# A change to a kernel

A Trainium2 kernel in raw Bass. Each change is traced through the code before it is run; then its result is given, and at the end why.

## The inputs

From the reference program:

~~~python
D_MODEL = 1024
BATCH = 1
SEQ = 512
DEPTH = 2
GLA_HEADS = 4
GLA_DK = 64
GLA_DV = 128
GLA_GATE_RANK = 16
GLA_GATE_TAU = 16.0
GLA_CHUNK = 64
ATT_HEADS = 8
ATT_HD = 64
DILATED_BRANCHES = ((128, 1), (512, 4), (2048, 16))
GLA_QK_W = GLA_HEADS * GLA_DK
GLA_V_W = GLA_HEADS * GLA_DV
ATT_W = ATT_HEADS * ATT_HD
AB_IN_W = 2 * GLA_QK_W + 2 * GLA_V_W + GLA_GATE_RANK + 3 * ATT_W
AB_OUT_W = GLA_V_W + ATT_W
D_RNN = 1024
RNN_BLOCKS = 8
RNN_BLOCK_W = D_RNN // RNN_BLOCKS
CONV_W = 4
LRU_C = 8.0
PEER_HEADS = 8
PEER_NKEYS = 128
PEER_EXPERTS = PEER_NKEYS * PEER_NKEYS
PEER_DQ = 256
PEER_TOPK = 16
PEER_BLOCK = 128
NORM_EPS = 1e-6
N_EVEN = (DEPTH + 1) // 2
N_ODD = DEPTH // 2
kernel_name = "hybrid_gla_dilated_rglru_peer"
_drawn_inputs = setup_inputs
def setup_inputs(seed: int = 0) -> dict:
    key = jax.random.key(seed)
    ks = jax.random.split(key, 24)
    nrm = jax.random.normal
    D = D_MODEL
    lru_u = jax.random.uniform(ks[14], (N_ODD, D_RNN), minval=0.9, maxval=0.999)
    lru_a = lru_u ** (1.0 / LRU_C)
    return {
        "x": nrm(ks[0], (BATCH, SEQ, D), jnp.float32),
        "mix_norm": 1.0 + 0.02 * nrm(ks[1], (DEPTH, D)),
        "ffn_norm": 1.0 + 0.02 * nrm(ks[2], (DEPTH, D)),
        "ab_w_in": nrm(ks[3], (N_EVEN, D, AB_IN_W)) * D ** -0.5,
        "gla_w_alpha": nrm(ks[4], (N_EVEN, GLA_GATE_RANK, GLA_QK_W)) * GLA_GATE_RANK ** -0.5,
        "gla_b_alpha": 0.1 * nrm(ks[5], (N_EVEN, GLA_QK_W)),
        "gla_head_gain": 1.0 + 0.02 * nrm(ks[6], (N_EVEN, GLA_V_W)),
        "ab_w_out": nrm(ks[7], (N_EVEN, AB_OUT_W, D)) * AB_OUT_W ** -0.5,
        "c_w_in": nrm(ks[8], (N_ODD, D, 2 * D_RNN)) * D ** -0.5,
        "c_conv_w": nrm(ks[9], (N_ODD, CONV_W, D_RNN)) * CONV_W ** -0.5,
        "c_conv_b": 0.02 * nrm(ks[10], (N_ODD, D_RNN)),
        "c_w_rgate": nrm(ks[11], (N_ODD, RNN_BLOCKS, RNN_BLOCK_W, RNN_BLOCK_W)) * RNN_BLOCK_W ** -0.5,
        "c_b_rgate": 0.02 * nrm(ks[12], (N_ODD, D_RNN)),
        "c_w_igate": nrm(ks[13], (N_ODD, RNN_BLOCKS, RNN_BLOCK_W, RNN_BLOCK_W)) * RNN_BLOCK_W ** -0.5,
        "c_b_igate": 0.02 * nrm(ks[15], (N_ODD, D_RNN)),
        "c_lambda": jnp.log(lru_a) - jnp.log1p(-lru_a),
        "c_w_out": nrm(ks[16], (N_ODD, D_RNN, D)) * D_RNN ** -0.5,
        "peer_w_query": nrm(ks[17], (DEPTH, D, PEER_HEADS * PEER_DQ)) * D ** -0.5,
        "peer_sub_keys": nrm(ks[18], (DEPTH, PEER_HEADS, 2, PEER_NKEYS, PEER_DQ // 2)) * (PEER_DQ // 2) ** -0.5,
        "peer_u": nrm(ks[19], (DEPTH, PEER_EXPERTS, D)) * D ** -0.5,
        "peer_v": nrm(ks[20], (DEPTH, PEER_EXPERTS, D)) * (PEER_HEADS * PEER_TOPK) ** -0.5,
        "final_norm": 1.0 + 0.02 * nrm(ks[21], (D,)),
    }
def setup_inputs(seed=0):
    import zlib
    import numpy as np
    out = dict(_drawn_inputs(seed))
    spreads = {}
    factors = {'ffn_norm': 6.536,
     'gla_b_alpha': 2.842,
     'gla_head_gain': 5.704,
     'c_b_rgate': 64.0,
     'c_b_igate': 39.407,
     'final_norm': 7.54}
    for name, (base, spread) in spreads.items():
        noise = np.random.default_rng([zlib.crc32(name.encode()), seed]).standard_normal(out[name].shape)
        drawn = base * np.exp(spread * noise) if base else spread * noise
        out[name] = __import__('jax').numpy.asarray(drawn.astype(out[name].dtype))
    for name, factor in factors.items():
        out[name] = (out[name] * factor).astype(out[name].dtype)
    return out
~~~

## The kernel

This version passes the check below. Parts that the changes do not touch are left out, as marked.

~~~python
import math
from contextlib import ExitStack
import numpy as np
import concourse.bass as bass
from concourse import mybir
F32 = mybir.dt.float32
I32 = mybir.dt.int32
U32 = mybir.dt.uint32
ALU = mybir.AluOpType
ACT = mybir.ActivationFunctionType
AX = mybir.AxisListType
P = 128
D = 1024
KD = D // P
T = 512
NT = T // P
EPS = 1e-6
BC = 256
GH, GDK, GDV, GRANK, GCHUNK = 4, 64, 128, 16, 64
GPAIRS = GH * GDK // P
GV_W = GH * GDV
GATE_TAU = 16.0
AH, AHD = 8, 64
BRANCHES = ((128, 1), (512, 4), (2048, 16))
RT = D // P
# ... lines 26 to 33 left out
NEG = -3.0e38
# ... lines 35 to 50 left out
    def at(self, name, place, shape, dt=F32):
# ... lines 52 to 60 left out
HALF = T // 2
# ... lines 62 to 74 left out
class Choice:
    PAIRS = PH // 2
    def __init__(self, nc, s, consts, scores, room):
# ... lines 78 to 80 left out
        self.at = room.sb("cand_at", [P, NCAND])
# ... lines 82 to 93 left out
        self.den = room.sb("den", [P, PH])
# ... lines 95 to 103 left out
    def best_of(self, dve, lists):
        nc, low, high = self.nc, slice(0, 8), slice(8, 16)
# ... lines 106 to 108 left out
        for values, copy, best, _ in lists:
            last = nc.vector.match_replace(copy, best[:, low], values, NEG)
        for values, copy, best, at in lists:
# ... lines 112 to 116 left out
        for _, copy, best, at in lists:
# ... lines 118 to 123 left out
    def candidates(self, dve, g, ks=range(2)):
        nc, n, of = self.nc, len(ks), slice(ks[0], ks[-1] + 1)
        halves, own = slice(4 * g + 2 * ks[0], 4 * g + 2 * ks[-1] + 2), self.topf[:, 2 * ks[0]:2 * ks[-1] + 2]
# ... lines 127 to 129 left out
        self.link(dve, nc.vector.tensor_scalar(tf[:, :, 0], tf[:, :, 0], float(NKEYS), None, ALU.mult))
        for src, dst in ((tv, self.cv), (tf, self.ci)):
            for a0, na, nb, at in CAND:
                out = dst[:, of, at:at + na * nb].rearrange("p h (a b) -> p h a b", a=na)
                one = src[:, :, 0, a0:a0 + na].unsqueeze(3).to_broadcast([P, n, na, nb])
                two = src[:, :, 1, 0:nb].unsqueeze(2).to_broadcast([P, n, na, nb])
                last = nc.vector.tensor_tensor(out, one, two, ALU.add)
        self.link(dve, last)
    def greatest(self, dve, g, ks=range(2)):
        of = slice(ks[0], ks[-1] + 1)
# ... lines 140 to 142 left out
        at = self.at[:].unsqueeze(1).to_broadcast([P, PK, NCAND])
# ... lines 144 to 152 left out
    def numbers(self, dve, p, g, ks=range(2)):
        nc = self.nc
        for k in ks:
            last = nc.vector.tensor_reduce(self.idf[:, k * PK:(k + 1) * PK], self.pick[k][:], AX.X, ALU.add)
        self.link(dve, last)
        slots, heads = slice((2 * g + ks[0]) * PK, (2 * g + ks[-1] + 1) * PK), slice(2 * g, 2 * g + 2)
# ... lines 159 to 170 left out
    def gates(self, dve, p, g):
        nc, heads = self.nc, slice(2 * g, 2 * g + 2)
        dve.wait_ge(self.exped, p * self.PAIRS + g + 1)
        self.link(dve, nc.vector.tensor_reduce(self.den[:, heads], self.best[:, heads], AX.X, ALU.add))
        self.link(dve, nc.vector.reciprocal(self.den[:, heads], self.den[:, heads]))
        nc.vector.tensor_tensor(self.gate[:, p % 2, 2 * g * PK:(2 * g + 2) * PK].rearrange("p (h k) -> p h k", h=2), self.best[:, heads],
                                self.den[:, heads].unsqueeze(2).to_broadcast([P, 2, PK]), ALU.mult).then_inc(self.gated, 1)
# ... lines 178 to 191 left out
class Experts:
    def __init__(self, nc, s, choice, A, consts, bank, resid, scale, gain_rows, ring, room):
        self.nc, self.choice, self.ones, self.ps, self.resid, self.scale = nc, choice, consts["diagonal"], bank, resid, scale
# ... lines 195 to 217 left out
    def row_inputs(self, dve, p):
# ... lines 219 to 222 left out
        self.nc.vector.scalar_tensor_tensor(self.ps[:, 6:8], self.resid[:, c].rearrange("p (a d) -> p a d", a=2), self.scale(p),
                                            self.gain[p // NT].rearrange("p (a d) -> p a d", a=2), ALU.mult, ALU.mult).then_inc(self.x_there, 1)
        dve.wait_ge(self.x_there, p + 1)
    def dot(self, dve, p, k):
# ... lines 227 to 229 left out
        self.nc.vector.tensor_tensor_reduce(out=row, in0=row, in1=self.ps[:, 6:8], scale=1.0, scalar=0.0, op0=ALU.mult, op1=ALU.add,
                                            accum_out=self.hid[:, k:k + 1]).then_inc(self.dotted, 1)
# ... lines 232 to 234 left out
    def place(self, act, p, k):
# ... lines 236 to 240 left out
        self.nc.scalar.activation(weight, weight, ACT.Copy, scale=self.choice.gate[:, p % 2, k:k + 1]).then_inc(self.weighed, 1)
# ... lines 242 to 244 left out
        self.nc.scalar.activation(self.diagonal[:, n % DIAGS], self.ones[:], ACT.Copy, scale=weight).then_inc(self.placed, 1)
    def add(self, dve, p):
# ... lines 247 to 251 left out
    def add_columns(self, p, a):
        cols = slice(a * T, (a + 1) * T)
        for r in range(2):
            rows = self.resid[r * SIDE:(r + 1) * SIDE, p % NT, cols]
            last = self.nc.vector.tensor_tensor(rows, self.ps[a * SIDE:(a + 1) * SIDE, 4 + r], rows, ALU.add)
# ... lines 257 to 263 left out
    def sum_rows(self, pe, p, k):
# ... lines 265 to 268 left out
        for a in range(2):
            for r in range(2):
                rows = slice(r * SIDE, (r + 1) * SIDE)
                last = self.nc.tensor.matmul(self.ps[a * SIDE:(a + 1) * SIDE, 4 + r], self.diagonal[rows, n % DIAGS],
                                             self.ring[n % self.bufs][rows, D + a * T:D + (a + 1) * T], start=k == 0, stop=k == HK - 1)
# ... lines 274 to 276 left out
class Weights:
    def __init__(self, nc, s, bufs, bank):
        self.nc, self.bufs, self.ps = nc, bufs, bank
# ... lines 280 to 287 left out
    def product(self, pe, b, xT, by_row, pieces=range(PIECES)):
        nc = self.nc
        w = self.bufs[b % self.count].rearrange("p (k c) -> p k c", k=KD)
        for n in pieces:
            a, d = divmod(n, KD)
            out, cols = self.ps[:, b % 2, a * HALF:(a + 1) * HALF], slice(a * P, (a + 1) * P)
# ... lines 294 to 305 left out
class Norms:
    def __init__(self, nc, s, resid, gains, ident, bank):
        self.nc, self.resid, self.gains, self.ident, self.ps = nc, resid, gains, ident, bank
        self.ss, self.ms, self.root, self.rs = (s.sb(f"n_{x}", [P, 8, 2]) for x in ("ss", "ms", "root", "rs"))
        self.squared, self.mean, self.rooted, self.scaled, self.normed, self.turned, self.x_there = (
            s.sem(f"n_{x}") for x in ("squared", "mean", "rooted", "scaled", "normed", "turned", "x_there"))
    def squares(self, act, n, rows, t):
        c = 2 * (n // 2 % 2) + t
        self.nc.scalar.activation(rows[:, t], self.resid[:, c], ACT.Square, accum_out=self.ss[:, n, t:t + 1]).then_inc(self.squared, 1)
    def rows_scaled(self, act, n, rows):
        act.wait_ge(self.scaled, n + 1)
        for t in range(2):
            c = 2 * (n // 2 % 2) + t
            self.nc.scalar.activation(rows[:, t], self.resid[:, c], ACT.Copy, scale=self.rs[:, n, t:t + 1]).then_inc(self.normed, 1)
# ... lines 320 to 322 left out
    def gain(self, act, n, xT, d, b):
        act.wait_ge(self.turned, 4 * n + d // 2 + 1)
        self.nc.scalar.activation(xT[:, d], self.ps[:, b, (d % 2) * HALF:(d % 2 + 1) * HALF], ACT.Copy,
                                  scale=self.gains[:, 2 * (n % 2) + n // 4, d:d + 1]).then_inc(self.x_there, 1)
# ... lines 327 to 329 left out
    def mean_dve(self, dve, n):
        dve.wait_ge(self.squared, 2 * n + 2)
        self.nc.vector.tensor_scalar(self.ms[:, n], self.ss[:, n], 1.0 / D, EPS, ALU.mult, ALU.add).then_inc(self.mean, 1)
    def scale_dve(self, dve, n):
        dve.wait_ge(self.rooted, n + 1)
        self.nc.vector.reciprocal(self.rs[:, n], self.root[:, n]).then_inc(self.scaled, 1)
    def turn(self, pe, n, rows):
        for t in range(2):
            pe.wait_ge(self.normed, n + t + 1)
            for d in range(KD):
                at = (d % 2) * HALF + t * P
                last = self.nc.tensor.transpose(self.ps[:, d // 2, at:at + P], rows[:, t, d * P:(d + 1) * P], self.ident[:])
                if t == 1 and d % 2 == 1:
                    last.then_inc(self.turned, 1)
    def turn_sums(self, pe, n, i):
        if i >= 2:
            pe.wait_ge(self.x_there, KD * n + 2 * (i - 1))
        for d in (2 * i, 2 * i + 1):
            for t in range(2):
                at = (d % 2) * HALF + t * P
                last = self.nc.tensor.transpose(self.ps[:, 2 + i % 2, at:at + P], self.resid[:, 2 * (n // 2 % 2) + t, d * P:(d + 1) * P], self.ident[:])
        last.then_inc(self.turned, 1)
class Tail:
    def __init__(self, nc, s, A, layer, out_blocks, firsts, weights, norms, bank, resid, scores, keys, q, rows, xT, choice):
        self.nc, self.layer, self.firsts, self.w, self.norms, self.ps, self.resid = nc, layer, firsts, weights, norms, bank, resid
# ... lines 355 to 379 left out
    def act_scores(self, act, hf, i):
# ... lines 381 to 386 left out
        for t in range(2):
            last = self.nc.scalar.activation(self.scores[:, 2 * hf + t, 2 * i:2 * i + 2].rearrange("p o c -> p (o c)"),
                                             self.ps[:, 2 + m % 2, t * 2 * NKEYS:(t + 1) * 2 * NKEYS], ACT.Copy,
                                             scale=self.norms.rs[:, self.n(hf), t:t + 1])
        last.then_inc(self.s_taken, 1)
    def out_dve(self, dve, hf, i):
# ... lines 393 to 395 left out
        self.nc.vector.tensor_tensor(out, self.w.result(b), out, ALU.add).then_inc(self.w.taken, 1)
# ... lines 397 to 433 left out
class First:
# ... lines 435 to 440 left out
    def __init__(self, nc, s, A, weights, norms, bank, resid, ident, place, own, rows):
        self.nc, self.A, self.w, self.norms, self.ps, self.resid, self.ident = nc, A, weights, norms, bank, resid, ident
        self.mixed = rows, own("mixed", 0, [P, 2, D])[0]
        self.xT = place("xT0", 0, [P, KD, HALF])
        self.qk = place("gla_qk", 2048, [P, 2 * GPAIRS, HALF])
        self.gv = place("gla_v", 3072, [P, 2, GV_W])
        self.gg = place("gla_gate", 4096, [P, 2, GV_W])
        self.glr = place("gate_rank", 5120, [P, HALF])
        self.aq = place("att_q", 5376, [P, AH // 2, HALF])
        self.ak = place("att_k", 6400, [P, AH // 2, T])
        self.av = place("att_v", 8448, [P, NT, AH * AHD])
# ... lines 452 to 456 left out
        self.head_gain = place("head_gain", 15872, [P, GV_W])
# ... lines 458 to 463 left out
        self.sg = own("gla_sg", 2048, [P, 2, GV_W])
        self.keN = own("gla_k_rows", 3584, [P, 2, M, P])
        self.sq = own("gla_sq", 2048, [P, 2, GV_W])
        self.sc, self.pr, self.pT, self.bias = (own(f"att_{x}", 1024 * k, [P, 2, T])[1] for k, x in enumerate(("s", "p", "pT", "bias")))
        self.mixT = own("mixT", 0, [P, KD, HALF])
        self.ss, self.root = s.sb("gla_ss", [P, 2, GH]), s.sb("gla_root", [P, 2, GH])
        self.mx, self.nb, self.den, self.rden = (s.sb(f"att_{x}", [P, 2 * 2 * AH]) for x in ("mx", "nb", "den", "rden"))
        names = ("consts ranked glr z_done zb absd ed lnd scand expd ended eke_d ke_there k_turned rows_there dec_there a_done masked kv_done "
                 "states o_done o_taken silu ssd rooted gla_done chain bias0 bias1 qk_done biased neg prob p_turned kept av_done recip av_taken "
                 "m_turned m_there").split()
        (self.consts, self.ranked, self.glr_there, self.z_done, self.zb, self.absd, self.ed, self.lnd, self.scand, self.expd, self.ended, self.eke_d,
         self.ke_there, self.k_turned, self.rows_there, self.dec_there, self.a_done, self.masked, self.kv_done, self.states, self.o_done,
         self.o_taken, self.silu, self.ssd, self.rooted, self.gla_done, self.chain, self.bias0, self.bias1, self.qk_done, self.biased, self.neg,
         self.prob, self.p_turned, self.kept, self.av_done, self.recip, self.av_taken, self.m_turned, self.m_there) = (
             s.sem(f"m_{x}") for x in names)
        self.bias_in = (self.bias0, self.bias1)
# ... lines 480 to 496 left out
    def sp_bias(self, sp, g, h):
        if g and h == 0:
            sp.wait_ge(self.gla_done, g + 1)
        if h >= 2:
            sp.wait_ge(self.biased, g * 2 * AH + 2 * (h - 2) + 2)
        sp.dma_start(self.bias[:, h % 2], self.A["att_bias"][h]).then_inc(self.bias_in[h % 2], 16)
# ... lines 503 to 520 left out
    def gla_scores_pe(self, pe, g, t):
# ... lines 522 to 525 left out
        for h in range(GH):
            m, r = h // 2, slice(GDK * (h % 2), GDK * (h % 2) + GDK)
# ... lines 528 to 530 left out
    def gla_turn_pe(self, pe, g):
# ... lines 532 to 534 left out
        for m in range(GPAIRS):
            for t in range(2):
                at = (m * 2 + t) * P
                last = self.nc.tensor.transpose(self.ps[:, self.T_BANK[g], at:at + P], self.ke[g][:, m, t * P:(t + 1) * P], self.ident[:])
        last.then_inc(self.k_turned, 1)
    def gla_kv_pe(self, pe, g):
        pe.wait_ge(self.rows_there, g + 1)
        pe.wait_ge(self.w.taken, self.until(g, 9))
        for c in range(4 - g):
            r, t = slice(GCHUNK * (c % 2), GCHUNK * (c % 2) + GCHUNK), c // 2
# ... lines 545 to 551 left out
    def gla_out_pe(self, pe, g, t):
        if t == 0:
            pe.wait_ge(self.states, g + 1)
        pe.wait_ge(self.masked, 2 * g + t + 1)
        if t:
            pe.wait_ge(self.o_taken, 2 * g + t)
        for h in range(GH):
            m, hh = h // 2, h % 2
            r, cols, o = slice(GDK * hh, GDK * hh + GDK), slice(m * GDV, (m + 1) * GDV), self.O_BANK[g][hh]
            last = self.nc.tensor.matmul(self.ps[:, o, cols], self.att[:, t, h], self.gv[:, t, h * GDV:(h + 1) * GDV], start=True, stop=False)
            for c in (2 * t, 2 * t + 1):
                half = GCHUNK * (c % 2)
                last = self.nc.tensor.matmul(self.ps[half:half + GCHUNK, o, cols], self.qd[g][r, m, c * GCHUNK:(c + 1) * GCHUNK],
                                             self.state[r, m, c], start=False, stop=True)
        last.then_inc(self.o_done, 1)
    def unit(self, g, u):
        return u // 2, u % 2, 2 * g + u % 2, g * 2 * AH + u
    def raw(self, g, x, t):
# ... lines 570 to 608 stand in the diff
            if d == 0:
                pe.wait_ge(self.gla_done, g + 1)
            for t in range(2):
                at = (d % 2) * HALF + t * P
                last = self.nc.tensor.transpose(self.ps[:, d // 2, at:at + P], self.mixed[g][:, t, d * P:(d + 1) * P], self.ident[:])
            if d % 2 == 1:
                last.then_inc(self.m_turned, 1)
    def out_wait_pe(self, pe, g):
        pe.wait_ge(self.m_there, 4 * (g + 1))
    def in_act(self, act, g, i):
        b = self.FIRST[g] + i
        act.wait_ge(self.w.used, b + 1)
        kind = self.kind(g, i)
        heads, cols = slice(2 * (kind // 3), 2 * (kind // 3) + 2), slice((kind % 2) * HALF, (kind % 2 + 1) * HALF)
        dst = (self.aq[:, heads] if kind in (0, 3) else self.ak[:, heads, g * HALF:(g + 1) * HALF] if kind in (1, 4) else
               self.av[:, 2 * g:2 * g + 2, cols] if kind in (2, 5) else self.qk[:, 2 * (kind - 6):2 * (kind - 6) + 2] if kind < 8 else
               self.gv[:, :, cols] if kind < 10 else self.gg[:, :, cols])
        self.nc.scalar.activation(dst, self.w.result(b), ACT.Copy).then_inc(self.w.taken, 1)
# ... lines 627 to 629 left out
    def gla_logs_act(self, act, g):
# ... lines 631 to 634 left out
        nc.scalar.activation(self.ln[g][:], self.e[g][:], ACT.Exp, scale=-1.0).then_inc(self.ed, 1)
        act.wait_ge(self.ed, g + 1)
        nc.scalar.activation(self.e[g][:], self.ln[g][:], ACT.Ln, bias=1.0).then_inc(self.lnd, 1)
    def gla_decays_act(self, act, g):
        nc = self.nc
        act.wait_ge(self.scand, GPAIRS * (g + 1))
        nc.scalar.activation(self.e[g][:], self.b[g][:], ACT.Exp, scale=1.0 / GATE_TAU).then_inc(self.expd, 1)
        nc.scalar.activation(self.ln[g][:], self.b[g][:], ACT.Exp, scale=-1.0 / GATE_TAU).then_inc(self.expd, 1)
        act.wait_ge(self.ended, g + 1)
        nc.scalar.activation(self.zt[g][:], self.zt[g][:], ACT.Exp, scale=1.0 / GATE_TAU).then_inc(self.eke_d, 1)
# ... lines 645 to 648 left out
    def gla_silu_act(self, act, g, c):
        act.wait_ge(self.ssd, g + 1)
        act.wait_ge(self.w.taken, self.until(g, 10 + c))
        cols = slice(c * BC, (c + 1) * BC)
        self.nc.scalar.activation(self.sg[g][:, :, cols], self.gg[:, :, cols], ACT.Sigmoid).then_inc(self.silu, 1)
    def gla_out_act(self, act, g, t):
        act.wait_ge(self.o_done, 2 * g + t + 1)
        o = self.mixed[g][:, t, 0:GV_W].rearrange("p (m a v) -> p a m v", a=2, v=GDV)
# ... lines 657 to 663 left out
    def att_exp_act(self, act, g, u):
        nc = self.nc
        h, tl, t, x = self.unit(g, u)
        w = (t + 1) * P
        act.wait_ge(self.neg, x + 1)
        if u >= 2:
            act.wait_ge(self.p_turned, x - 1)
        nc.scalar.activation(self.pr[:, x % 2, 0:w], self.sc[:, x % 2, 0:w], ACT.Exp, bias=self.nb[:, x:x + 1], scale=float(AHD) ** -0.5,
                             accum_out=self.den[:, x:x + 1]).then_inc(self.prob, 1)
    def att_keep_act(self, act, g, u):
        nc = self.nc
        h, tl, t, x = self.unit(g, u)
        w = (t + 1) * P
        act.wait_ge(self.p_turned, x + 1)
        if u >= 2:
            act.wait_ge(self.av_done, x - 1)
        nc.scalar.activation(self.pT[:, x % 2, 0:w], self.turned(g, x, t), ACT.Copy).then_inc(self.kept, 1)
# ... lines 681 to 688 left out
    def gla_z_dve(self, dve, g):
        nc = self.nc
        dve.wait_ge(self.z_done, g + 1)
        for m in range(GPAIRS):
            last = nc.vector.tensor_scalar(self.zt[g][:, m], self.ps[:, self.Z_BANK[g], m * HALF:(m + 1) * HALF], self.b_alpha[:, m:m + 1], None,
                                           ALU.add)
# ... lines 695 to 697 left out
    def gla_scan_dve(self, dve, g):
# ... lines 699 to 701 left out
        for m in range(GPAIRS):
            nc.vector.tensor_tensor_scan(b[:, m], self.scan_mask[:], self.ln[g][:, m], 0.0, ALU.mult, ALU.add).then_inc(self.scand, 1)
# ... lines 704 to 707 left out
    def gla_keys_dve(self, dve, g):
# ... lines 709 to 711 left out
        nc.vector.scalar_tensor_tensor(self.qd[g][:], self.qk[:, 0:M], float(GDK) ** -0.5, self.e[g][:], ALU.mult, ALU.mult)
# ... lines 713 to 720 left out
    def gla_states_dve(self, dve, g):
# ... lines 722 to 724 left out
        for c in range(chunks):
            for m in range(GPAIRS):
                at = m * HALF + c // 2 * GDV
                new, end = self.ps[:, self.KV_BANK[g][c % 2], at:at + GDV], (c + 1) * GCHUNK - 1
                last = nc.vector.scalar_tensor_tensor(self.state[:, m, c + 1], self.state[:, m, c], self.e[g][:, m, end:end + 1], new,
                                                      ALU.mult, ALU.add)
# ... lines 731 to 733 left out
    def gla_squares_dve(self, dve, g):
        nc, o = self.nc, self.mixed[g][:, :, 0:GV_W]
        dve.wait_ge(self.o_taken, 2 * g + 2)
        self.link(dve, nc.vector.tensor_tensor(self.sq[g][:], o, o, ALU.mult))
        self.link(dve, nc.vector.tensor_reduce(self.ss[:], self.sq[g][:].rearrange("p t (h v) -> p t h v", v=GDV), AX.X, ALU.add))
        nc.vector.tensor_scalar(self.ss[:], self.ss[:], 1.0 / GDV, EPS, ALU.mult, ALU.add).then_inc(self.ssd, 1)
    def gla_gated_dve(self, dve, g, c):
        dve.wait_ge(self.silu, 2 * g + c + 1)
        cols = slice(c * BC, (c + 1) * BC)
        o, sg = self.mixed[g][:, :, cols], self.sg[g][:, :, cols]
        self.link(dve, self.nc.vector.tensor_tensor(sg, sg, self.gg[:, :, cols], ALU.mult))
        last = self.nc.vector.tensor_tensor(o, o, sg, ALU.mult)
        if c:
            last.then_inc(self.gla_done, 1)
    def gla_scale_dve(self, dve, g):
        nc = self.nc
        dve.wait_ge(self.rooted, g + 1)
        self.link(dve, nc.vector.reciprocal(self.root[:], self.root[:]))
        for t in range(2):
            of = self.mixed[g][:, t, 0:GV_W].rearrange("p (h v) -> p h v", v=GDV)
            last = nc.vector.tensor_tensor(of, of, self.root[:, t].unsqueeze(2).to_broadcast([P, GH, GDV]), ALU.mult)
# ... lines 755 to 783 stand in the diff
    def __init__(self, nc, s, A, weights, norms, tail, bank, xT, xb, gb, xc, ig, av, rows, wr, wi, experts):
        self.nc, self.A, self.w, self.norms, self.tail, self.ps, self.xT, self.xb, self.gb, self.xc = nc, A, weights, norms, tail, bank, xT, xb, gb, xc
        self.ig, self.av, self.rg, self.rows, self.wr, self.wi, self.experts = ig, av, gb, rows, wr, wi, experts
        self.cw, self.vec, self.sp8 = s.sb("conv_w", [P, RT, CONV]), s.sb("vec", [P, 4, RT]), s.sb("sp8", [P, 8, RT])
        self.hc = s.sb("h_carry", [P, RT])
        self.hx = s.sb("h_first", [P, RT])
        self.mid = bank[:, 2:4].rearrange("p b (a t) -> p (b a) t", a=2)
        (self.loaded, self.chain, self.conved, self.carried, self.g_done, self.gated, self.exps, self.lam_abs, self.lam_exp, self.sp_there,
         self.q_there, self.q_rooted, self.y_there, self.a_squared, self.bent, self.mid_read) = (s.sem(f"rec_{x}") for x in (
             "loaded", "chain", "conved", "carried", "g_done", "gated", "exps", "lam_abs", "lam_exp", "sp_there", "q_there", "q_rooted", "y_there",
             "a_squared", "bent", "mid_read"))
        self.links = 0
    LOADED = 7 * 16
    def link(self, dve, ins):
        self.links += 1
        ins.then_inc(self.chain, 1)
        dve.wait_ge(self.chain, self.links)
    def sp_constants(self, sp):
        A = self.A
# ... lines 803 to 808 left out
    def softplus_act(self, act):
# ... lines 810 to 813 left out
        nc.scalar.activation(self.sp8[:, 1], self.sp8[:, 0], ACT.Exp, scale=-1.0).then_inc(self.lam_exp, 1)
# ... lines 815 to 832 left out
    def gate_act(self, act, hf, g):
        nc = self.nc
        act.wait_ge(self.g_done, hf * RT + g + 1)
        nc.scalar.activation(self.rg[hf][:, g], self.ps[:, 2 + g % 2, 0:HALF], ACT.Sigmoid, bias=self.vec[:, 1, g:g + 1])
        nc.scalar.activation(self.ig[hf][:, g], self.ps[:, 2 + g % 2, HALF:], ACT.Sigmoid, bias=self.vec[:, 2, g:g + 1]).then_inc(self.gated, 1)
    def decays_act(self, act, hf):
# ... lines 839 to 841 left out
        for g in range(RT):
            nc.scalar.activation(self.av[:, g], self.rg[hf][:, g], ACT.Exp, scale=self.sp8[:, 6, g:g + 1]).then_inc(self.exps, 1)
# ... lines 844 to 846 left out
        nc.scalar.activation(self.xb[:, :, CONV - 1:], self.av[:], ACT.Square).then_inc(self.a_squared, 1)
    def tangents_act(self, act, hf, h):
# ... lines 849 to 851 left out
        for g in range(M):
            self.nc.scalar.activation(self.mid[:, g], self.rg[hf][:, M * h + g], ACT.Tanh, scale=self.sp8[:, 7, M * h + g:M * h + g + 1]).then_inc(self.bent, 1)
# ... lines 854 to 857 left out
    def conv_dve(self, dve, hf, h, k):
        nc, x, cw, M = self.nc, self.xb, self.cw, RT // 2
        last = CONV - 1
# ... lines 861 to 868 left out
        for g in range(M * h, M * h + M):
            mid, tap, part = self.mid[:, g - M * h], x[:, g, last - k:last - k + HALF], cw[:, g, last - k:CONV - k]
            if k == 0:
                ins = nc.vector.tensor_scalar(mid, tap, part, self.vec[:, 0, g:g + 1], ALU.mult, ALU.add)
            elif k < 3:
                ins = nc.vector.scalar_tensor_tensor(mid, tap, part, mid, ALU.mult, ALU.add)
            else:
                nc.vector.scalar_tensor_tensor(self.xc[:, g], tap, part, mid, ALU.mult, ALU.add).then_inc(self.conved, 1)
# ... lines 877 to 881 left out
    def bend_dve(self, dve, hf, h):
        nc, M, x = self.nc, RT // 2, 2 * hf + h
        g = slice(M * h, M * h + M)
# ... lines 885 to 887 left out
        nc.vector.scalar_tensor_tensor(q, q, 1.0, self.mid, ALU.add, ALU.mult).then_inc(self.q_there, 1)
# ... lines 889 to 894 left out
    def scan_dve(self, dve, hf):
        nc = self.nc
        dve.wait_ge(self.mid_read, 2 * hf + 2)
        if hf:
            self.link(dve, nc.vector.tensor_tensor(self.hx[:], self.av[:, :, 0], self.hc[:], ALU.mult))
            self.link(dve, nc.vector.tensor_tensor(self.xc[:, :, 0], self.xc[:, :, 0], self.hx[:], ALU.add))
        for g in range(RT):
            ins = nc.vector.tensor_tensor_scan(self.ig[hf][:, g], self.av[:, g], self.xc[:, g], 0.0, ALU.mult, ALU.add)
# ... lines 903 to 905 left out
    def y_dve(self, dve, hf):
        dve.wait_ge(self.w.taken, self.FIRST[hf] + self.IN)
        self.nc.vector.tensor_tensor(self.av[:], self.gb[hf][:], self.ig[hf][:], ALU.mult).then_inc(self.y_there, 1)
    def softplus_dve(self, dve):
# ... lines 910 to 912 left out
        self.link(dve, nc.vector.tensor_scalar(tmp, e, 2.0, None, ALU.add))
        self.link(dve, nc.vector.reciprocal(tmp, tmp))
        self.link(dve, nc.vector.tensor_tensor(z, e, tmp, ALU.mult))
        self.link(dve, nc.vector.tensor_tensor(z2, z, z, ALU.mult))
        self.link(dve, nc.vector.tensor_scalar(acc, z2, 1.0 / 17, 1.0 / 15, ALU.mult, ALU.add))
        for k in (13, 11, 9, 7, 5, 3, 1):
            self.link(dve, nc.vector.tensor_tensor(acc, acc, z2, ALU.mult))
            self.link(dve, nc.vector.tensor_scalar(acc, acc, 1.0 / k, None, ALU.add))
# ... lines 921 to 923 left out
        self.link(dve, nc.vector.tensor_tensor(acc, acc, tmp, ALU.add))
# ... lines 925 to 949 left out
class Final:
# ... lines 951 to 957 left out
    def sp(self, sp):
# ... lines 959 to 961 left out
        for a in range(2):
            sp.wait_ge(self.there, NT + a)
            sp.dma_start(self.out[:, NT - 1, a * T:(a + 1) * T], self.rows[:, NT - 1, a * T:(a + 1) * T]).then_inc(self.stored, 16)
# ... lines 965 to 970 left out
    def last_squares_act(self, act):
        for a in range(2):
            act.wait_ge(self.experts.half_added, a + 1)
            cols = slice(a * T, (a + 1) * T)
            self.nc.scalar.activation(self.rows[:, NT - 1, cols], self.resid[:, NT - 1, cols], ACT.Square, scale=float(D) ** -0.5,
                                      accum_out=self.halves[:, a:a + 1]).then_inc(self.squared, 1)
    def last_mean_dve(self, dve):
        dve.wait_ge(self.squared, NT + 1)
        self.nc.vector.scalar_tensor_tensor(self.ms[:, NT - 1:NT], self.halves[:, 0:1], EPS, self.halves[:, 1:2], ALU.add,
                                            ALU.add).then_inc(self.mean, 1)
    def last_dve(self, dve):
        nc, c = self.nc, NT - 1
        dve.wait_ge(self.rooted, NT)
        nc.vector.reciprocal(self.rs[:, c:c + 1], self.root[:, c:c + 1]).then_inc(self.scaled, 1)
        dve.wait_ge(self.scaled, NT)
        for a in range(2):
            cols = slice(a * T, (a + 1) * T)
            nc.vector.scalar_tensor_tensor(self.rows[:, c, cols], self.resid[:, c, cols], self.rs[:, c:c + 1], self.gain[:, cols], ALU.mult,
                                           ALU.mult).then_inc(self.there, 1)
    def squares_act(self, act, c):
        act.wait_ge(self.experts.added, NT + c + 1)
        self.nc.scalar.activation(self.rows[:, c], self.resid[:, c], ACT.Square, accum_out=self.ss[:, c:c + 1]).then_inc(self.squared, 1)
# ... lines 993 to 995 left out
    def mean_dve(self, dve, c):
        dve.wait_ge(self.squared, c + 1)
        self.nc.vector.tensor_scalar(self.ms[:, c:c + 1], self.ss[:, c:c + 1], 1.0 / D, EPS, ALU.mult, ALU.add).then_inc(self.mean, 1)
    def dve(self, dve, c):
        nc = self.nc
        dve.wait_ge(self.rooted, c + 1)
        nc.vector.reciprocal(self.rs[:, c:c + 1], self.root[:, c:c + 1]).then_inc(self.scaled, 1)
# ... lines 1003 to 1011 left out
ATT_AT = 4
# ... lines 1013 to 1021 left out
def trunk(nc, A, out):
    with Scope(nc, "main") as s:
        resid = s.sb("resid", [P, NT, D])
        gains = s.sb("gains", [P, 4, KD])
        ident = s.sb("ident", [P, P])
        iota = s.sb("iota", [P, P])
        diagonal = s.sb("ones", [P, SIDE])
        consts = {"ident": ident, "iota": iota, "diagonal": diagonal}
        bank = s.ps("bank", [P, 8, T])
# ... lines 1031 to 1040 left out
        norms = Norms(nc, s, resid, gains, ident, bank)
        ring = room.sb("ring", [P, BUFS, 2 * D])
        mix0 = First(nc, s, A, weights, norms, bank, resid, ident, place, own, ring[:, 0].rearrange("p (t d) -> p t d", t=2))
# ... lines 1044 to 1047 left out
        xT, av = place("xT1", 4128, [P, KD, HALF]), place("a_gate", 6176, [P, RT, HALF])
# ... lines 1049 to 1053 left out
        scale = lambda p: norms.rs[:, p // 2 * 2 + 1, p % 2:p % 2 + 1]
        experts = Experts(nc, s, choice, A, consts, bank, resid, scale, gain_rows, [ring[:, k] for k in range(BUFS)], room)
        mix1 = Recurrent(nc, s, A, weights, norms, tail1, bank, xT, xb, own("gate_x", 0, [P, RT, HALF]), xc, own("i_gate", 2048, [P, RT, HALF]),
                         av, rows1, wr, wi, experts)
# ... lines 1058 to 1063 left out
        def _(sp):
# ... lines 1065 to 1067 left out
            sp.dma_start(ident[:], A["ident"]).then_inc(loaded[0], 16)
# ... lines 1069 to 1077 left out
            for g in range(2):
# ... lines 1079 to 1086 left out
                for h in range(heads, AH):
# ... lines 1088 to 1107 left out
        def _(act):
# ... lines 1109 to 1116 left out
            for n in range(mix0.IN * weights.PIECES):
# ... lines 1118 to 1132 left out
                if n % 6 == 5 and 0 <= n // 6 - 8 < 2 * AH:
                    mix0.att_exp_act(act, 0, n // 6 - 8)
                if n % 6 == 3 and 0 <= n // 6 - 9 < 2 * AH:
                    mix0.att_keep_act(act, 0, n // 6 - 9)
# ... lines 1137 to 1153 left out
            for p in range(2 * NT):
                hf = 0 if p < NT else 1
                for k in range(HK):
# ... lines 1157 to 1170 left out
                            if k == ends(p, 0, i - 4) + 7:
                                tail0.act_scores(act, 0, i)
                        if k == 46:
                            mix0.rank_act(act, 1)
                        if k == 50:
                            mix0.gla_logs_act(act, 1)
                        if k == 57:
                            mix0.gla_decays_act(act, 1)
                        if k == 70:
                            mix0.gla_rows_act(act, 1)
                        if k in (78, 82):
                            mix0.gla_out_act(act, 1, (k - 78) // 4)
                        if k == 86:
                            mix0.gla_silu_act(act, 1, 0)
                            mix0.gla_silu_act(act, 1, 1)
                        if k == 88:
                            mix0.gla_root_act(act, 1)
                    for i in range(mix0.IN):
# ... lines 1189 to 1199 stand in the diff
                        tail, half = tails[p]
                        for i in range(4):
                            if k == ends(p, OUT_AT[p], i) + (7 if p == 1 else 9):
                                tail.act_gains(act, half, i)
                        if k == ASK_AT[p] + 2:
                            tail.act_squares(act, half)
                        if k == ASK_AT[p] + 6:
                            norms.root_mean(act, tail.n(half))
                        for i in range(PH):
                            if k == ends(p, ASK_AT[p], i) + (3 if p == 1 else 4):
                                tail.act_q(act, half, i)
                            if k == ends(p, ASK_AT[p], i) + (7 if p == 1 else 8):
                                tail.act_scores(act, half, i)
                    if p in (2, 4):
                        if k == 4:
                            mix1.act_squares(act, hf)
                        if k == 5 and p == 2:
                            mix1.softplus_act(act)
# ... lines 1218 to 1245 left out
        def _(dve):
# ... lines 1247 to 1253 left out
            for u in range(2 * AH + 2):
                mix0.att_dve(dve, 0, u)
# ... lines 1256 to 1280 left out
            for p in range(2 * NT):
# ... lines 1282 to 1284 left out
                for k in range(HK):
                    experts.dot(dve, p, k)
                    if p and k == 1:
                        experts.add(dve, p - 1)
# ... lines 1289 to 1298 left out
                    if p == 0:
# ... lines 1300 to 1308 left out
                            choice.picked(dve)
                        if k in (19, 36, 51):
                            choice.numbers(dve, 0, k // 17)
                        if k in (23, 40, 54):
                            choice.gates(dve, 0, k // 18)
                        if k == 49:
                            mix0.gla_z_dve(dve, 1)
                        if k == 53:
                            mix0.gla_scan_dve(dve, 1)
                        if k == 60:
                            mix0.gla_keys_dve(dve, 1)
                        if k in (63, 67):
                            mix0.gla_mask_dve(dve, 1, (k - 63) // 4)
                        if k == 74:
                            mix0.gla_states_dve(dve, 1)
                        if k == 85:
                            mix0.gla_squares_dve(dve, 1)
                        if k == 90:
                            mix0.gla_scale_dve(dve, 1)
# ... lines 1328 to 1336 stand in the diff
                            if k == ends(p, OUT_AT[p], i) + (3 if p == 1 else 5):
                                tail.out_dve(dve, half, i)
                        if k == ASK_AT[p] + 4:
                            norms.mean_dve(dve, tail.n(half))
                        if k == ASK_AT[p] + 8:
                            norms.scale_dve(dve, tail.n(half))
                    if p in (2, 4):
                        if k == 6:
                            norms.mean_dve(dve, p + 2)
                        if k == 8:
                            norms.scale_dve(dve, p + 2)
                        if k == 12 and p == 2:
                            mix1.softplus_dve(dve)
                        if k in (36, 38, 40, 42):
                            mix1.conv_dve(dve, hf, 0, (k - 36) // 2)
                        if k in (50, 52, 54, 56):
                            mix1.conv_dve(dve, hf, 1, (k - 50) // 2)
                        if k in (84, 94):
                            mix1.bend_dve(dve, hf, k // 94)
# ... lines 1356 to 1370 left out
        def _(pe):
            pe.wait_ge(loaded[0], 32)
            mix0.turn_pe(pe, 0)
            for n in range(mix0.IN * weights.PIECES):
# ... lines 1375 to 1379 left out
                if n % 6 == 2 and 0 <= n // 6 - 8 < 2 * AH + 2:
                    mix0.att_pe(pe, 0, n // 6 - 8)
# ... lines 1382 to 1402 left out
            for p in range(2 * NT):
                hf = 0 if p < NT else 1
                for k in range(HK):
                    experts.sum_rows(pe, p, k)
                    if p == 0:
                        if k == 0:
                            pe.wait_ge(norms.x_there, KD * 3)
                        for x in paced(p, k, 0, 4 * weights.PIECES):
                            tail0.pe_query_piece(pe, 0, 4 * weights.PIECES + x)
                        if k == 35:
                            tail0.pe_scores(pe, 0, PH - 1)
                        for x in paced(p, k, IN_AT, mix0.IN * weights.PIECES):
                            mix0.in_piece(pe, 1, x)
                        if k == 42:
                            pe.wait_ge(tail0.s_taken, PH)
                            mix0.rank_pe(pe, 1)
                        if k == 45:
                            mix0.z_pe(pe, 1)
                        if k in (59, 63):
                            mix0.gla_scores_pe(pe, 1, (k - 59) // 4)
                        if k == 66:
                            mix0.gla_turn_pe(pe, 1)
                        if k == 70:
                            mix0.gla_kv_pe(pe, 1)
# ... lines 1427 to 1435 stand in the diff
                            mix0.out_wait_pe(pe, 1)
                    if p in tails:
                        tail, half = tails[p]
                        if k == 4 and p > 1:
                            pe.wait_ge(mix1.y_there, half + 1)
                            pe.wait_ge(mix1.gated, (half + 1) * RT)
                        for x in paced(p, k, OUT_AT[p], 4 * weights.PIECES):
                            tail.pe_out_piece(pe, half, x, av if p > 1 else mix0.mixT[1])
                        for i in range(4):
                            if k == ends(p, OUT_AT[p], i) + (3 if p == 1 else 4):
                                tail.pe_turn(pe, half, i)
                        for x in paced(p, k, ASK_AT[p], PH * weights.PIECES):
                            tail.pe_query_piece(pe, half, x)
                        if k == ends(p, ASK_AT[p], PH - 1) + (3 if p == 1 else 4):
                            tail.pe_scores(pe, half, PH - 1)
                    if p in (2, 4):
                        if k == 8:
                            mix1.turn_pe(pe, hf)
# ... lines 1454 to 1461 left out
def kernel(**inputs):
# ... lines 1463 to 1468 left out
    def columns(v):
        return np.ascontiguousarray(v.reshape(-1, P).T)
    qk, vw, aw = GH * GDK, GV_W, AH * AHD
# ... lines 1472 to 1476 left out
    delta = (T - P) + np.arange(P)[:, None] - np.arange(T)[None, :]
# ... lines 1478 to 1480 left out
    slopes = 2.0 ** (-8.0 * np.arange(1, AH + 1) / AH)
    with np.errstate(divide="ignore"):
        penalty = np.where(count > 0, np.log(np.maximum(count, 1)), -1e30)
    att_bias = (math.sqrt(AHD) * (penalty[:, None, :] - slopes[None, :, None] * delta[:, None, :])).astype(np.float32)
    j, i = np.arange(P)[:, None], np.arange(P)[None, :]
    causal = np.tile(((j <= i) & (j // GCHUNK == i // GCHUNK)).astype(np.int32), (1, GH))
    arrays = {
        "x": x["x"].reshape(T, D),
        "gains": np.stack([columns(x[n][k]) for n in ("mix_norm", "ffn_norm") for k in range(2)], axis=1),
        "ident": np.eye(P, dtype=np.float32),
# ... lines 1491 to 1522 left out
    out = nc.dram_tensor("out_0", (T, D), F32, kind="ExternalOutput").ap()
# ... lines 1524 to 1526 left out
~~~

## The check

Each version is built for the chip and then run in the instruction-level simulator with its race detector on. The run must end, and the outputs must be finite and agree with the reference within bounds. A version can fail by a data race, a semaphore race, a deadlock, NaN or inf, wrong values, a read of memory that it has not written, or a refusal by the build. The simulator fills memory that was never written with NaN and refuses most reads of bytes that still belong to an earlier tile. The race detector takes semaphore waits and drains, with what follows from them, as order. Queue order serves between TensorE's matmuls and transposes, except in the row-tile case below; on another engine it does not order a compute instruction's write after an earlier compute instruction's read, whatever the distance. It also counts as data races, when nothing orders them, two engines on one PSUM bank and 32-partition quadrant, reads included; two matmuls from different row tiles of one tiling mode into one bank and quadrant; and two Pool instructions in which different Q7 cores both read or both write the same 16 partitions, the cores being counted from each operand's start partition. A wait on an engine's compute instruction covers its earlier compute instructions. Most reads of SBUF or PSUM bytes last written under another tensor's name are refused, padding included.

## Change 1, to the kernel above

~~~diff
--- before.py
+++ after.py
@@ -570,39 +570,45 @@
         return self.ps[:, x % 2 if g else 5, 0:(t + 1) * P]
     def turned(self, g, x, t):
         return self.ps[:, 2 if g else 6, 0:(t + 1) * P]
-    def sums(self, g):
-        return self.ps[:, 3 if g else 7, 0:AHD]
-    def att_pe(self, pe, g, u):
-        nc, n = self.nc, 2 * AH
+    def sums(self, g, x):
+        return self.ps[:, 3, x % 2 * AHD:(x % 2 + 1) * AHD] if g else self.ps[:, 7, 0:AHD]
+    def att_qk_pe(self, pe, g, u):
         if u == 0 and g:
             pe.wait_ge(self.gla_done, g + 1)
             pe.wait_ge(self.w.taken, self.FIRST[g] + self.IN)
         if u in (0, AH):
             pe.wait_ge(self.w.taken, self.until(g, 5 if u else 2))
+        h, tl, t, x = self.unit(g, u)
+        r = slice(AHD * (h % 2), AHD * (h % 2) + AHD)
+        if u >= 1 + g:
+            pe.wait_ge(self.biased, x - g)
+        self.nc.tensor.matmul(self.raw(g, x, t), self.aq[r, h // 2, tl * P:(tl + 1) * P],
+                              self.ak[r, h // 2, 0:(t + 1) * P], start=True, stop=True).then_inc(self.qk_done, 1)
+    def att_turn_pe(self, pe, g, u):
+        h, tl, t, x = self.unit(g, u)
+        pe.wait_ge(self.prob, x + 1)
+        if u >= 1:
+            pe.wait_ge(self.kept, x)
+        for k in range(t + 1):
+            last = self.nc.tensor.transpose(self.turned(g, x, t)[:, k * P:(k + 1) * P], self.pr[:, x % 2, k * P:(k + 1) * P], self.ident[:])
+        last.then_inc(self.p_turned, 1)
+    def att_sum_pe(self, pe, g, u):
+        h, tl, t, x = self.unit(g, u)
+        pe.wait_ge(self.kept, x + 1)
+        if u > g * (u % 2):
+            pe.wait_ge(self.av_taken, x - g * (u % 2))
+        for k in range(t + 1):
+            last = self.nc.tensor.matmul(self.sums(g, x), self.pT[:, x % 2, k * P:(k + 1) * P],
+                                         self.av[:, k, h * AHD:(h + 1) * AHD], start=k == 0, stop=k == t)
+        last.then_inc(self.av_done, 1)
+    def att_pe(self, pe, g, u):
+        n = 2 * AH
         if u < n:
-            h, tl, t, x = self.unit(g, u)
-            r = slice(AHD * (h % 2), AHD * (h % 2) + AHD)
-            if u >= 1 + g:
-                pe.wait_ge(self.biased, x - g)
-            nc.tensor.matmul(self.raw(g, x, t), self.aq[r, h // 2, tl * P:(tl + 1) * P],
-                             self.ak[r, h // 2, 0:(t + 1) * P], start=True, stop=True).then_inc(self.qk_done, 1)
+            self.att_qk_pe(pe, g, u)
         if 1 <= u <= n:
-            h, tl, t, x = self.unit(g, u - 1)
-            pe.wait_ge(self.prob, x + 1)
-            if u - 1 >= 1:
-                pe.wait_ge(self.kept, x)
-            for k in range(t + 1):
-                last = nc.tensor.transpose(self.turned(g, x, t)[:, k * P:(k + 1) * P], self.pr[:, x % 2, k * P:(k + 1) * P], self.ident[:])
-            last.then_inc(self.p_turned, 1)
+            self.att_turn_pe(pe, g, u - 1)
         if u >= 2:
-            h, tl, t, x = self.unit(g, u - 2)
-            pe.wait_ge(self.kept, x + 1)
-            if u > 2:
-                pe.wait_ge(self.av_taken, x)
-            for k in range(t + 1):
-                last = nc.tensor.matmul(self.sums(g), self.pT[:, x % 2, k * P:(k + 1) * P],
-                                        self.av[:, k, h * AHD:(h + 1) * AHD], start=k == 0, stop=k == t)
-            last.then_inc(self.av_done, 1)
+            self.att_sum_pe(pe, g, u - 2)
     def mix_turn_pe(self, pe, g):
         pe.wait_ge(self.av_taken, (g + 1) * 2 * AH)
         for d in (4, 5, 6, 7, 0, 1, 2, 3):
@@ -755,29 +761,32 @@
         self.link(dve, last)
         o = self.mixed[g][:, :, 0:GV_W]
         self.link(dve, nc.vector.tensor_tensor(o, o, self.head_gain[:].unsqueeze(1).to_broadcast([P, 2, GV_W]), ALU.mult))
+    def att_bias_dve(self, dve, g, u):
+        h, tl, t, x = self.unit(g, u)
+        w = (t + 1) * P
+        dve.wait_ge(self.bias_in[h % 2], 16 * (g * AH // 2 + h // 2 + 1))
+        dve.wait_ge(self.qk_done, x + 1)
+        if u >= 2:
+            dve.wait_ge(self.prob, x - 1)
+        self.nc.vector.tensor_tensor_reduce(out=self.sc[:, x % 2, 0:w], in0=self.raw(g, x, t), in1=self.bias[:, h % 2, T - w:T],
+                                            scale=1.0, scalar=NEG, op0=ALU.add, op1=ALU.max,
+                                            accum_out=self.mx[:, x:x + 1]).then_inc(self.biased, 1)
+        dve.wait_ge(self.biased, x + 1)
+        self.nc.vector.tensor_scalar(self.nb[:, x:x + 1], self.mx[:, x:x + 1], -float(AHD) ** -0.5, None, ALU.mult).then_inc(self.neg, 1)
+    def att_out_dve(self, dve, g, u):
+        h, tl, t, x = self.unit(g, u)
+        dve.wait_ge(self.prob, x + 1)
+        self.nc.vector.reciprocal(self.rden[:, x:x + 1], self.den[:, x:x + 1]).then_inc(self.recip, 1)
+        dve.wait_ge(self.recip, x + 1)
+        dve.wait_ge(self.av_done, x + 1 + g * (1 - u % 2))
+        self.nc.vector.tensor_scalar(self.mixed[g][:, tl, GV_W + h * AHD:GV_W + (h + 1) * AHD],
+                                     self.sums(g, x),
+                                     self.rden[:, x:x + 1], None, ALU.mult).then_inc(self.av_taken, 1)
     def att_dve(self, dve, g, u):
-        nc, scale = self.nc, float(AHD) ** -0.5
         if u < 2 * AH:
-            h, tl, t, x = self.unit(g, u)
-            w = (t + 1) * P
-            dve.wait_ge(self.bias_in[h % 2], 16 * (g * AH // 2 + h // 2 + 1))
-            dve.wait_ge(self.qk_done, x + 1)
-            if u >= 2:
-                dve.wait_ge(self.prob, x - 1)
-            nc.vector.tensor_tensor_reduce(out=self.sc[:, x % 2, 0:w], in0=self.raw(g, x, t), in1=self.bias[:, h % 2, T - w:T],
-                                           scale=1.0, scalar=NEG, op0=ALU.add, op1=ALU.max,
-                                           accum_out=self.mx[:, x:x + 1]).then_inc(self.biased, 1)
-            dve.wait_ge(self.biased, x + 1)
-            nc.vector.tensor_scalar(self.nb[:, x:x + 1], self.mx[:, x:x + 1], -scale, None, ALU.mult).then_inc(self.neg, 1)
+            self.att_bias_dve(dve, g, u)
         if u >= 2:
-            h, tl, t, x = self.unit(g, u - 2)
-            dve.wait_ge(self.prob, x + 1)
-            nc.vector.reciprocal(self.rden[:, x:x + 1], self.den[:, x:x + 1]).then_inc(self.recip, 1)
-            dve.wait_ge(self.recip, x + 1)
-            dve.wait_ge(self.av_done, x + 1)
-            nc.vector.tensor_scalar(self.mixed[g][:, tl, GV_W + h * AHD:GV_W + (h + 1) * AHD],
-                                    self.sums(g),
-                                    self.rden[:, x:x + 1], None, ALU.mult).then_inc(self.av_taken, 1)
+            self.att_out_dve(dve, g, u - 2)
 class Recurrent:
     IN = 2 * RT // 2
     FIRST = (48, 68)
@@ -1189,11 +1198,14 @@
                         if p * HK + k == ends(0, IN_AT, i) + 3:
                             mix0.in_act(act, 1, i)
                     if p == 1:
-                        u = (k - ATT_AT - 4) // 2
-                        if k % 2 == 0 and 0 <= u < 2 * AH:
-                            mix0.att_exp_act(act, 1, u)
-                        if k % 2 == 0 and 0 < u <= 2 * AH:
-                            mix0.att_keep_act(act, 1, u - 1)
+                        for h in range(AH):
+                            at = k - ATT_AT - 4 * h
+                            if at in (6, 8):
+                                mix0.att_keep_act(act, 1, 2 * h + at // 8)
+                        for h in range(AH):
+                            if k == ATT_AT + 4 * h + 4:
+                                mix0.att_exp_act(act, 1, 2 * h)
+                                mix0.att_exp_act(act, 1, 2 * h + 1)
                         if k == OUT_AT[p]:
                             mix0.mix_turn_act(act, 1)
                     if p in tails:
@@ -1328,9 +1340,13 @@
                         if k in (92, 94):
                             mix0.gla_gated_dve(dve, 1, (k - 92) // 2)
                     if p == 1:
-                        u = (k - ATT_AT - 4) // 2
-                        if k % 2 == 0 and 0 <= u < 2 * AH + 2:
-                            mix0.att_dve(dve, 1, u)
+                        for h in range(AH):
+                            at = k - ATT_AT - 4 * h
+                            if at == 11:
+                                mix0.att_out_dve(dve, 1, 2 * h)
+                                mix0.att_out_dve(dve, 1, 2 * h + 1)
+                            if at in (2, 3):
+                                mix0.att_bias_dve(dve, 1, 2 * h + at - 2)
                     if p in tails:
                         tail, half = tails[p]
                         for i in range(4):
@@ -1427,9 +1443,16 @@
                         if k in (74, 78):
                             mix0.gla_out_pe(pe, 1, (k - 74) // 4)
                     if p == 1:
-                        u = (k - ATT_AT) // 2
-                        if k % 2 == 0 and 0 <= u < 2 * AH + 2:
-                            mix0.att_pe(pe, 1, u)
+                        for h in range(AH):
+                            at = k - ATT_AT - 4 * h
+                            if at == 9:
+                                mix0.att_sum_pe(pe, 1, 2 * h)
+                                mix0.att_sum_pe(pe, 1, 2 * h + 1)
+                            if at == 0:
+                                mix0.att_qk_pe(pe, 1, 2 * h)
+                                mix0.att_qk_pe(pe, 1, 2 * h + 1)
+                            if at in (5, 7):
+                                mix0.att_turn_pe(pe, 1, 2 * h + at // 7)
                         if k == OUT_AT[p] - 4:
                             mix0.mix_turn_pe(pe, 1)
                         if k == OUT_AT[p]:
~~~

### Trace

1. The hunks in order.
 - `sums(g, x)`: for g=1, bank 3 columns 0..63 or 64..127 by x%2; for g=0, still bank 7 columns 0..63.
 - `att_pe` is split into `att_qk_pe`, `att_turn_pe` and `att_sum_pe`. The `av_taken` wait of the sums changes for g=1.
 - `att_dve` is split into `att_bias_dve` and `att_out_dve`. The `av_done` wait changes for g=1, and the scale is written inline.
 - ACT at p=1: exps in pairs at offset 4 of each head, keeps at 6 and 8.
 - DVE at p=1: biases at 2 and 3, outs at 11.
 - PE at p=1: QK pair at 0, turns at 5 and 7, sums pair at 9.

2. Does g=0 stay as it was? `att_pe` calls qk(u), turn(u-1), sum(u-2) in the old order. The sum's guard is `u > 0` with a wait for x, which is the old `u > 2` on the shifted index. The out's wait is `x + 1 + 0`. `sums(0, x)` is the old slice. `-float(AHD) ** -0.5` parses as -(64 ** -0.5) = -0.125, the old `-scale`. Nothing changes for g=0.

3. Order of g=1, with j = k - 4 and x = 16 + u.
 - PE: j=0 qk0,1; j=4 qk2,3; j=5 turn0; j=7 turn1; j=8 qk4,5; j=9 sum0,1 then turn2 (h=0 precedes h=1); j=11 turn3; j=12 qk6,7; j=13 sum2,3, turn4. Last: j=28 qk14,15; j=33 sum12,13, turn14; j=35 turn15; j=37 sum14,15.
 - ACT: j=4 exp0,1; j=6 keep0; j=8 keep1, exp2,3; j=10 keep2; j=12 keep3, exp4,5. Last keep15 at j=36.
 - DVE: j=2,3 bias0,1; j=6,7 bias2,3; j=10 bias4; j=11 out0,1 then bias5. Last outs at j=39.
 Every unit 0..15 appears once and in ascending order on each engine, so counts such as `x + 1` still name their unit.

4. Raw scores, banks 0 and 1. qk(u) writes bank x%2 and waits `biased >= x - 1` from u=2. For u=2 that is 17, so bias0, the previous reader of bank 0, is complete. qk3 needs 18, bias1. qk0 and qk1 have no biased wait, but qk0 waits `gla_done` and `w.taken` at `FIRST + IN`, and qk1 follows on the same PE queue. The weights' results in banks 0 and 1 have then been read. While bias0 reads bank 0, qk1 writes only bank 1. Separate banks close this.

5. `sc` and `pr`, two slots each. bias(u) waits `prob >= x - 1`, so exp(u-2) has read the slot. exp(u) waits `neg >= x + 1` for its operands, and `p_turned >= x - 1` so that turn(u-2) has read `pr`. Exps issued in pairs use slots 0 and 1. exp2 needs 17 turns, turn0 at j=5; exp3 needs turn1 at j=7. Both were issued earlier than j=8. `mx`, `nb`, `den` and `rden` have a column per x.

6. The turned bank, bank 2. turn(u) waits `prob >= x + 1` and, for u≥1, `kept >= x`, so keep(u-1) has left the bank. keep(u) waits `p_turned >= x + 1`. With one bank this alternates strictly. turn2 at j=9 needs keep1 at j=8.

7. `pT`, two slots. keep(u) waits `av_done >= x - 1`, so sum(u-2) is finished. keep2 at j=10 needs sum0 at j=9; keep3 at j=12 needs sum1 at j=9. sum(u) waits `kept >= x + 1`, so sum1 has keep1.

8. Bank 3 is the new sharing. Can PE write one half while DVE reads the other? Column separation would not help, since a collision goes by bank and quadrant.
 - out0 waits `av_done >= 16 + 1 + 1 = 18`: sum0 and sum1 both complete. out1 waits 18 too.
 - sum2, even, waits `av_taken >= 18`: out0 and out1 complete. sum3, odd, waits `x - 1 = 18`, already met on that queue.
 - sum14 waits 30 (outs through 13); out14 waits 32 (both last sums).
 PE writes and DVE reads alternate by pair. The suspicion closes on `x + 1 + g * (1 - u % 2)` together with `x - g * (u % 2)`.

9. Does `start` of sum1 spoil sum0? The Trainium skill's PSUM page says `first_mm` clears written bits over the whole bank, not data. sum0's group of t+1 = 3 matmuls is already finished, and sum1's 4 matmuls start their own columns afresh. sum0's data survives until out0. The two groups are never interleaved.

10. Does sum1 lack a needed wait for an earlier user of bank 3? `u > 1` is false, so it has none, yet it follows sum0 on PE, which passed the earlier users' ordering. The previous DVE reads through `gla_done` lie before qk0. The removed wait on out0 protected only the columns that sum1 no longer writes.

11. Can the new order deadlock? Each wait points to a smaller j: exp(4) on neg(2,3); turn(5) on exp(4); keep(6) on turn(5); turn(7) on keep(6); keep(8) on turn(7); sum(9) on keep(8); out(11) on sum(9); sum2(13) on out(11). bias4 (10) waits on exp2 (8); qk4 (8) on bias2 (6); qk5 on bias3 (7). Same-j orders: on PE at 9 the sums need keep1, not turn2; on ACT at 8 keep1 needs turn1, and exp2 needs turn0. No cycle among these. The expert operations between them keep their k positions, though their bodies are partly unseen.

12. The bias DMA: `sp_bias` for h waits `biased` at 16 + 2(h-2) + 2, the second unit of head h-2. bias(u) waits its slot's 16·(4 + h//2 + 1). For h=2, biased 18 comes at j=3 and the data is wanted at j=10, so no cycle forms. Each slot keeps its own semaphore.

13. The tail of the stage. `mix_turn_pe` at `OUT_AT[1] - 4` waits `av_taken` 32. The last sums are now PE k=41 (before: 38), the last keep is k=40 as before, and the last outs are DVE k=43 (before: 42). If `OUT_AT[1]` were 45 or less, PE would wait for its own later sums at k=41, or reach them out of order. The value stands in left-out lines. The old out ended at DVE k=42, so a useful turn would start near or after that, but no printed line proves it. At equality, k=41, the head loop issues the sums before the `if k == OUT_AT[p] - 4` line.

14. `mixT` overlays the attention buffers. Its writer follows the mix transposes, which follow all 32 outs; those follow all sums, keeps and exps. Operands are the old ones with another column start in bank 3; 128 fp32 columns fit 2 KiB, and DVE still has one PSUM input.

15. Weighing. The riskiest new access is the pair of sums in bank 3 against DVE's outs, and it is closed by the `av_done` wait for both sums and the `av_taken` wait of the even sum. The remaining risk is the unseen `OUT_AT[1]`, which would mean a deadlock if small. The printed lines show no fault, so the forecast is that this version passes.

Verdict before the run: it passes the check (chance of passing: 86 in 100).

### Result

The version passed the check. It also gave the right result on a Trainium2 chip.

## Why change 1 passed

A near version failed with a data race:

~~~text
PsumBankConflict: PSUM bank conflict (core 0): DVE READ(main_bank) and the earlier PE WRITE(main_bank) both use PSUM bank 3, partitions 0-31, and nothing orders them: the earlier instruction is PE instruction #1444 and engine DVE is only synchronized with PE instructions through #1440.
Prior Instruction I-20700 :  PE Matmult out=[dt.float32@main_bank_set+1600:[[4096, 128], [1, 64]]] in=[dt.float32@main_att_v_80_set+1536:[[2048, 128], [1, 64]], dt.float32@main_att_pT1_116_set+896:[[1024, 128], [1, 128]]] start_tensor_calc=False stop_tensor_calc=True tile_size=(128, 128) tile_position=(0, 0)  update:S[main_m_av_done]++1
[cut]
~~~

From that version to this one:

~~~diff
--- before.py
+++ after.py
@@ -779,5 +779,5 @@
         self.nc.vector.reciprocal(self.rden[:, x:x + 1], self.den[:, x:x + 1]).then_inc(self.recip, 1)
         dve.wait_ge(self.recip, x + 1)
-        dve.wait_ge(self.av_done, x + 1)
+        dve.wait_ge(self.av_done, x + 1 + g * (1 - u % 2))
         self.nc.vector.tensor_scalar(self.mixed[g][:, tl, GV_W + h * AHD:GV_W + (h + 1) * AHD],
                                      self.sums(g, x),
~~~

For the second group, `sums(g, x)` puts both units of a head in PSUM bank 3: even in columns 0..63, odd in 64..127. PE issues the two sums back to back, so DVE could read the even result while PE still writes the odd one. The checker's stated rule and the Trainium skill's PSUM page both count conflicts by bank and 32-partition quadrant, so separate columns do not help.

What keeps it right is `dve.wait_ge(self.av_done, x + 1 + g * (1 - u % 2))`. For the first even unit x=16, so the wait is 18: both sums are complete. In the other direction, `pe.wait_ge(self.av_taken, x - g * (u % 2))` holds the next even sum, x=18, until both reads are done.

The near version waited for `x + 1`, here 17, which covers only the even sum. Its message shows this. DVE is synchronized through PE #1440, and the unordered write is #1444. Output offset 1600 is 3 × 512 + 64, the odd half of bank 3; the instruction has `stop_tensor_calc=True` and updates `av_done`. The odd unit has t=3, so four matmuls: #1444 is its last and #1440 fits as the even unit's last. The offsets +896 (slot 1, k=3) and +1536 (k=3) name that same matmul.

The trace in hindsight. The forecast was right. Step 8 decided it: out0 and out1 wait for 18, sum2 waits for `av_taken` 18, and PE writes alternate with DVE reads by pair.

One count is false. Step 13 says "If `OUT_AT[1]` were 45 or less"; the true bound is 44 or less. At 45 the turn falls at k=41, where the last sums are issued first.

The last sentence of step 10 is false as well. The removed `av_taken` wait of the odd sum did not protect only columns: it also kept PE's write of the odd sum from meeting DVE's read of the even one in bank 3. The near version shows the conflict that remains without it, and the longer `av_done` wait now orders that pair.

Step 13 also rested on the left-out value of `OUT_AT[1]` and a guess from the old schedule; the pass settles that no deadlock arises there. Step 10 leaned on `gla_done` for bank 3's earlier users, whose bank numbers are left out; the pass shows the checker found them ordered.

To carry over. When two results that had taken turns in a PSUM bank are placed side by side in it and produced in pairs, check that the first read waits for the last write of the pair and that the next pair's first write waits for both reads, since disjoint columns of one bank and quadrant still conflict.
